# A change to a kernel

A Trainium2 kernel in raw Bass. Each change is traced through the code before it is run; then its result is given, and at the end why.

## The inputs

From the reference program:

~~~python
D_MODEL = 1024
BATCH = 1
SEQ = 512
DEPTH = 1
A_HEADS = 4
A_QK_DIM = 64
A_V_DIM = 128
A_WIDTH = A_HEADS * A_V_DIM
B_WIDTH = 512
B_CONV = 3
C_HEADDIM = 64
C_WIDTH = 512
C_HEADS = C_WIDTH // C_HEADDIM
C_GROUPS = 2
C_HPG = C_HEADS // C_GROUPS
C_STATE = 128
C_CONV = 4
C_CONV_CH = C_WIDTH + 2 * C_GROUPS * C_STATE
DT_MIN = 1e-3
DT_MAX = 1e-1
D_HEADS = 4
D_HEAD_DIM = 128
D_WIDTH = D_HEADS * D_HEAD_DIM
Q_BLOCK = 128
N_BRANCH = 4
BRANCH_WIDTH = 512
CHUNK = 64
D_FF = 2816
FFN_CONV = 3
EPS = 1e-6
NEG = -1e30
SPLITS = (A_HEADS * A_QK_DIM, A_HEADS * A_QK_DIM, A_WIDTH, A_WIDTH, A_HEADS, A_HEADS,
          B_WIDTH, B_WIDTH, B_WIDTH,
          C_WIDTH, C_CONV_CH, C_HEADS,
          D_WIDTH, D_WIDTH, D_WIDTH,
          N_BRANCH * D_MODEL)
P_IN = sum(SPLITS)
SPLIT_POINTS = tuple(int(v) for v in np.cumsum(SPLITS)[:-1])
kernel_name = 'hybrid_gated_mlstm_shortconv_ssd_stickbreak'
_drawn_inputs = setup_inputs
def setup_inputs(seed: int = 0) -> dict:
    key = jax.random.key(seed)
    ks = jax.random.split(key, 22)
    f32 = jnp.float32
    def nrm(k, shape, scale):
        return jax.random.normal(k, shape, f32) * scale
    def gain(k, shape):
        return 1.0 + 0.1 * jax.random.normal(k, shape, f32)
    dt0 = jnp.exp(jax.random.uniform(ks[9], (DEPTH, C_HEADS), f32, math.log(DT_MIN), math.log(DT_MAX)))
    return {
        'x': nrm(ks[0], (BATCH, SEQ, D_MODEL), 1.0),
        'mix_norm_g': gain(ks[1], (DEPTH, D_MODEL)),
        'w_in': nrm(ks[2], (DEPTH, D_MODEL, P_IN), D_MODEL ** -0.5),
        'a_igate_b': nrm(ks[3], (DEPTH, A_HEADS), 0.1),
        'a_fgate_b': jnp.linspace(3.0, 6.0, A_HEADS, dtype=f32)[None, :] + nrm(ks[4], (DEPTH, A_HEADS), 0.1),
        'a_norm_g': gain(ks[5], (DEPTH, A_WIDTH)),
        'b_conv_w': nrm(ks[6], (DEPTH, B_CONV, B_WIDTH), B_CONV ** -0.5),
        'c_conv_w': nrm(ks[7], (DEPTH, C_CONV, C_CONV_CH), C_CONV ** -0.5),
        'c_conv_b': nrm(ks[8], (DEPTH, C_CONV_CH), 0.02),
        'c_dt_bias': jnp.log(jnp.expm1(dt0)),
        'c_a_log': jnp.log(jax.random.uniform(ks[10], (DEPTH, C_HEADS), f32, 1.0, 16.0)),
        'c_d_skip': gain(ks[11], (DEPTH, C_HEADS)),
        'c_norm_g': gain(ks[12], (DEPTH, C_WIDTH)),
        'w_lift': nrm(ks[13], (DEPTH, N_BRANCH, BRANCH_WIDTH, D_MODEL), BRANCH_WIDTH ** -0.5),
        'w_out': nrm(ks[14], (DEPTH, D_MODEL, D_MODEL), D_MODEL ** -0.5),
        'ffn_norm_g': gain(ks[15], (DEPTH, D_MODEL)),
        'w_up': nrm(ks[16], (DEPTH, D_MODEL, 2 * D_FF), D_MODEL ** -0.5),
        'ffn_conv_w': nrm(ks[17], (DEPTH, FFN_CONV, 2 * D_FF), FFN_CONV ** -0.5),
        'ffn_conv_b': nrm(ks[18], (DEPTH, 2 * D_FF), 0.02),
        'w_down': nrm(ks[19], (DEPTH, D_FF, D_MODEL), D_FF ** -0.5),
        'final_norm_g': gain(ks[20], (D_MODEL,)),
    }
def setup_inputs(seed=0):
    import zlib
    import numpy as np
    out = dict(_drawn_inputs(seed))
    spreads = {}
    factors = {'a_igate_b': 8.0, 'c_conv_b': 5.022, 'ffn_conv_b': 4.88}
    for name, (base, spread) in spreads.items():
        noise = np.random.default_rng([zlib.crc32(name.encode()), seed]).standard_normal(out[name].shape)
        drawn = base * np.exp(spread * noise) if base else spread * noise
        out[name] = jnp.asarray(drawn.astype(out[name].dtype))
    for name, factor in factors.items():
        out[name] = (out[name] * factor).astype(out[name].dtype)
    return out
~~~

## The kernel

This version passes the check below. Parts that the changes do not touch are left out, as marked.

~~~python
from contextlib import ExitStack
import numpy as np
import concourse.bass as bass
from concourse import mybir
ALU = mybir.AluOpType
ACT = mybir.ActivationFunctionType
F32 = mybir.dt.float32
F32R = mybir.dt.float32r
P = 128
T = 512
D = 1024
KD = D // P
FF = 2816
NFF = FF // P
NB = T // P
BLK_W = [T - P * j for j in range(NB)]
BLK_O = [sum(BLK_W[:j]) for j in range(NB)]
PACK = sum(BLK_W)
EPS = 1e-6
NEG = -1e30
LINE = 512
A_HEADS, C_HEADS, D_HEADS = 4, 8, 4
A_SCALE = 64 ** -0.5
D_SCALE = 128 ** -0.5
U_DQ, U_DK, U_DV = 0, 4, 8
U_SMALL = 12
U_AQ, U_AK, U_AV, U_AO = 13, 15, 17, 21
U_XBC, U_GL_D, U_Z, U_B = 25, 33, 45, 49
U_GL_A, U_GL_B, U_GL_C = 61, 73, 85
U_OUT = 97
U_UP = U_OUT + KD
U_DOWN = U_UP + 2 * NFF
N_STREAM = U_DOWN
DOWN_K = [6, 6, 5, 5]
DOWN_K0 = [0, 6, 12, 17]
N_UNITS = U_DOWN + 4 * KD
RING = 4
GL = {U_GL_D: 0, U_GL_A: 1, U_GL_B: 0, U_GL_C: 1}
D_AT = [12 + 4 * h for h in range(D_HEADS)]
A_AT = [33 + 4 * h for h in range(A_HEADS)]
C_T = 52
C_AT = [C_T + 2 + 5 * (h // 2) + 2 * (h % 2) for h in range(C_HEADS)]
C_Y = [C_AT[2 * p + 1] + 2 for p in range(4)]
C_SQ = C_Y[3] + 2
V_MIX, V_FFN, V_FIN, V_AG = 0, 8, 16, 24
V_BCW, V_CCW, V_CCB, V_CNG, V_DSK = 28, 40, 72, 80, 84
V_FCW = 88
N_VEC = V_FCW + 4 * 2 * NFF
# ... lines 49 to 54 left out
        elif u in (U_DV + 1, U_DV + 3, U_AV + 1, U_AV + 3):
# ... lines 56 to 63 left out
def build(nc, w_stream, w_down, xT, vecs, rowsm, outT):
# ... lines 65 to 70 left out
        for _ in range(n):
            counts[who] += 1
            order.append((who, counts[who]))
    PEEL = 4
# ... lines 75 to 81 left out
    UPS = 2 * NFF - PEEL
    DOWN_READ = DVE0 + UPS
    DOWN_BANK = [(TILES0 + BANK0 + q) % 4 for q in range(2)]
    TH = T // 2
    def toks(e):
        return slice(e * TH, e * TH + TH)
    def gb(o):
        return GB[bank_of[o]]
    ctx = ExitStack()
    base = 16512
    def at(name, shape, dt, offset):
        return nc.alloc_sbuf_tensor_at(name, shape, dt, offset=offset)
    class Map:
        def __init__(self, offset):
            self.at = offset
        def put(self, name, shape, dt=F32):
            size = 4 * int(np.prod(shape[1:]))
            t = at(name, shape, dt, self.at)
            self.at += (size + 31) // 32 * 32
            return t
    m = Map(base)
    raw = m.put("raw", [P, RING, 1024])
    w_hi = m.put("w_hi", [P, RING, 1024], F32R)
    w_lo = m.put("w_lo", [P, RING, 1024], F32R)
# ... lines 106 to 114 left out
    vec = m.put("vec", [P, N_VEC])
    fcw = vec[:, V_FCW:N_VEC].rearrange("p (t c) -> p t c", c=4)
    fin_g = vec[:, V_FIN:V_FIN + KD].rearrange("p (k one) -> p k one", one=1)
    rsm = m.put("rsm", [40, 4])
    cst = m.put("cst", [P, 4])
    m.at = base + (m.at - base + LINE - 1) // LINE * LINE
# ... lines 121 to 125 left out
    m.at = G0 + 3 * 4 * 4 * T
# ... lines 127 to 134 left out
    zy = m.put("zy", [P, 4, T])
    xbc = m.put("xbc", [P, 8, T])
    stg = m.put("stg", [P, 2, T])
    nmb = m.put("nmb", [P, T])
    enb = m.put("enb", [P, T])
    Y1 = m.at
    y_hi1 = m.put("y_hi1", [P, 4, T], F32R)
    y_lo1 = m.put("y_lo1", [P, 4, T], F32R)
    assert m.at <= 229344, m.at
    y_hi, y_lo = (y_hi0, y_hi1), (y_lo0, y_lo1)
    g = Map(G0)
    dq, dk, dv = (g.put(n, [P, 4, T]) for n in ("dq", "dk", "dv"))
    x_in = at("x_in", [P, KD, T], F32, C0 + 4 * 4 * T)
    aq = at("aq", [P, A_HEADS, T], F32, C0)
    g = Map(Y1)
    negm = g.put("negm", [P, T])
    g_sp = g.put("g_sp", [40, T])
    g_ab = g.put("g_ab", [40, T])
    g_x = g.put("g_x", [40, T])
    g_row = g.put("g_row", [P, T])
    g_nm = g.put("g_nm", [4, 2, T])
    g_i = g.put("g_i", [4, T])
    g = Map(C0 + 4 * 4 * T)
    a_run = g.put("a_run", [40, PACK])
    g_one = g.put("g_one", [40, T])
# ... lines 160 to 175 left out
    assert g.at <= 229344
    x1 = at("x1", [P, KD, T], F32, C0 + 5 * 4 * T)
    assert C0 + 5 * 4 * T >= G0 + 4 * T * (8 + NFF + 2) and Y1 >= C0 + 13 * 4 * T
    x_n2 = at("x_n2", [P, KD, T], F32, A0)
    assert G0 + 4 * T * (8 + 2) <= A0 and A0 + 4 * T * KD <= C0
    x2 = at("x2", [P, KD, T], F32, base + 3 * RING * 4096)
    GB = [ctx.enter_context(nc.psum_tensor(f"gb{i}", [P, T], F32)) for i in range(4)]
    X = [ctx.enter_context(nc.psum_tensor(f"xb{i}", [P, T], F32)) for i in range(4)]
    O_LAST, O_SUM = (GB[DOWN_BANK[1]], X[1]), (X[0], X[2])
    scr = nc.dram_tensor("scr_rows", [8, T], F32).ap()
    scr_x = nc.dram_tensor("scr_x", [P, KD, T], F32).ap()
    scr_a = nc.dram_tensor("scr_a", [8, PACK], F32).ap()
    names = """raw0 raw1 raw2 raw3 x0 x1 x2 x3 x4 x5 x6 x7 vec_loaded rsm_loaded built filled masks masks_r
        hi_ready lo_ready unit_done psum_read_dve psum_read_act act_own dve_own
        xg_hi xg_ready n1_sqr n1_acc n1_sum n1_rstd n1_xn n1_hi xn_ready
        merged_put merged_hi merged_ready
        d_scores d_masked d_soft_in d_soft d_sp_hi d_sp_lo d_suffix d_expo d_weights d_out d_hi d_lo
        g_log g_rows g_en g_trans g_cols rows_out a_out
        a_nm a_en a_arg a_dec a_scores a_w a_wsum a_numden a_h a_sq a_sum a_rstd a_y a_hi a_lo
        b_hi b_lo x_tap z_made
        c_trans c_xdt c_cb c_cbm c_abc c_arg c_dec c_w c_y c_z c_sq c_acc c_sum c_rstd c_fin c_hi c_lo
        x_again x1_out x1_back wo_hi wo_xg_ready wo_sq wo_acc n2_sum n2_rstd n2_xn n2_hi n2_ready
        f_tap f_tap1 f_conv f_silu f_h f_hi f_lo o_sq o_gain o_acc o_last o_sum o_rstd o_fin o_fin_pool
        out_stored""".split()
    S = {n: ctx.enter_context(nc.semaphore(n)) for n in names}
    block = ctx.enter_context(nc.Block())
    FIN_POOL = (2, 5, 7)
    FIN_DVE = (0, 1, 3, 4, 6)
    def gain(v, k):
        return vec[:, v + k:v + k + 1]
    def mg(k):
        return (y_hi0[:, k, :], y_lo0[:, k, :]) if k < 4 else (xn_hi[:, k, :], xn_lo[:, k, :])
    def x1g(k):
        return (xn_hi[:, k, :], xn_lo[:, k, :]) if k < 4 else (y_hi1[:, k - 4, :], y_lo1[:, k - 4, :])
    def merged_at(s):
        return {U_GL_C + 4: (0, 1), U_GL_C + 7: (2, 3), U_OUT - 1: (4, 5), U_OUT: (6, 7)}.get(s, ())
    N2_AT = {1: (0, 1, 2), 2: (3, 4, 5, 6, 7), 3: ()}
    def blk(j):
        return slice(BLK_O[j], BLK_O[j] + BLK_W[j])
    def diag(j):
        return slice(BLK_O[j], BLK_O[j] + P)
    @block.sync
    def _(sp):
        for k in range(KD):
            sp.dma_start(x_in[:, k, :], xT[:, k, :]).then_inc(S[f"x{k}"], 16)
            for r in {0: (0, 1), KD - 1: (2, 3)}.get(k, ()):
                sp.dma_start(raw[:, r, :], w_stream[r]).then_inc(S[f"raw{r}"], 16)
        with sp.Fori(1, U_DOWN // RING) as i:
            for r in range(RING):
                sp.wait_ge(S["lo_ready"], RING * i - RING + r + 1)
                sp.dma_start(raw[:, r, :], w_stream[RING * i + r]).then_inc(S[f"raw{r}"], 16)
        r = 0
        sp.wait_ge(S["lo_ready"], U_DOWN - RING)
        sp.dma_start(raw[:, r, :], w_stream[U_DOWN - 1]).then_inc(S[f"raw{r}"], 16)
        for q in range(4 * KD):
            u = U_DOWN + q
            sp.wait_ge(S["lo_ready"], u - RING + 1)
            n = DOWN_K[q % 4] * P
            sp.dma_start(raw[:, u % RING, 0:n], w_down[q][:, 0:n]).then_inc(S[f"raw{u % RING}"], 16)
        for e in range(2):
            for k in range(KD):
                if k in FIN_POOL:
                    sp.wait_ge(S["o_fin_pool"], len(FIN_POOL) * e + FIN_POOL.index(k) + 1)
                else:
                    sp.wait_ge(S["o_fin"], len(FIN_DVE) * e + FIN_DVE.index(k) + 1)
                sp.dma_start(outT[:, k, toks(e)], x2[:, k, toks(e)]).then_inc(S["out_stored"], 16)
        sp.wait_ge(S["out_stored"], 16 * 2 * KD)
    @block.gpsimd
    def _(pool):
        pool.dma_start(rsm[:], rowsm).then_inc(S["rsm_loaded"], 16)
        pool.memset(ones[:], 1.0).then_inc(S["built"], 1)
        pool.memset(cst[:, 0:1], 1.0).then_inc(S["built"], 1)
        pool.memset(cst[:, 1:2], EPS).then_inc(S["built"], 1)
        for k in range(KD):
            pool.wait_ge(S["n1_sqr"], k + 1)
            sq = (nmb, enb)[k % 2]
            if k == 0:
                ins = pool.tensor_copy(stg[:, 0, :], sq[:])
            else:
                ins = pool.tensor_tensor(stg[:, 0, :], stg[:, 0, :], sq[:], ALU.add)
            ins.then_inc(S["n1_acc"], 1)
            pool.wait_ge(S["n1_acc"], k + 1)
        pool.wait_ge(S["n1_rstd"], 1)
        for k in range(KD):
            pool.tensor_tensor(x_in[:, k, :], x_in[:, k, :], stg[:, 1, :], ALU.mult).then_inc(S["n1_xn"], 1)
        pool.memset(ident[:], 0.0).then_inc(S["filled"], 1)
        pool.memset(tri[:], 1.0).then_inc(S["filled"], 1)
        pool.memset(causal[:], 1.0).then_inc(S["filled"], 1)
        pool.wait_ge(S["filled"], 3)
        pool.affine_select(out=ident[:], in_=ident[:], compare_op=ALU.not_equal, fill=1.0, base=0,
                           pattern=[[-1, P]], channel_multiplier=1).then_inc(S["masks"], 1)
        pool.affine_select(out=tri[:], in_=tri[:], compare_op=ALU.is_ge, fill=0.0, base=0,
                           pattern=[[-1, P]], channel_multiplier=1).then_inc(S["masks"], 1)
        pool.affine_select(out=causal[:], in_=causal[:], compare_op=ALU.is_ge, fill=0.0, base=0,
                           pattern=[[1, P]], channel_multiplier=-1).then_inc(S["masks"], 1)
        pool.wait_ge(S["unit_done"], U_DV)
        pool.memset(negm[:], 0.0).then_inc(S["filled"], 1)
        pool.memset(g_x[:], 0.0).then_inc(S["masks"], 1)
        pool.memset(g_row[:], 0.0).then_inc(S["masks"], 1)
        for h in range(A_HEADS):
            z0 = 64 * (1 - h % 2)
            pool.wait_ge(S["masks"], 5 + h)
            pool.memset(aq[z0:z0 + 64, h, :], 0.0).then_inc(S["masks"], 1)
        pool.wait_ge(S["masks"], 9)
        pool.wait_ge(S["filled"], 4)
        pool.affine_select(out=negm[:], in_=negm[:], compare_op=ALU.is_ge, fill=NEG, base=-1,
                           pattern=[[1, T]], channel_multiplier=-1).then_inc(S["masks"], 1)
        pool.wait_ge(S["xn_ready"], KD)
        pool.memset(g_one[:], 1.0).then_inc(S["masks"], 1)
        pool.wait_ge(S["g_rows"], 1)
        pool.wait_ge(S["g_en"], 1)
# ... lines 287 to 290 left out
        for h in range(A_HEADS):
            if h:
                pool.wait_ge(S["a_arg"], 4 * h)
            pool.dma_start(nmb[:], scr[h:h + 1, :].to_broadcast([P, T])).then_inc(S["a_nm"], 16)
            if h:
                pool.wait_ge(S["a_h"], h)
            pool.dma_start(enb[:], scr[4 + h:5 + h, :].to_broadcast([P, T])).then_inc(S["a_en"], 16)
        for h in range(C_HEADS):
            if h:
# ... lines 300 to 303 left out
        pool.wait_ge(S["c_lo"], 4)
        pool.dma_start(x1[:], xT).then_inc(S["x_again"], 16)
        pool.wait_ge(S["psum_read_dve"], DVE0 - PEEL)
        pool.dma_start(scr_x, x1[:]).then_inc(S["x1_out"], 16)
        pool.wait_ge(S["n2_rstd"], 1)
        for k in range(KD):
            pool.tensor_tensor(x_n2[:, k, :], x1[:, k, :], f_rs[:], ALU.mult).then_inc(S["n2_xn"], 1)
        pool.wait_ge(S["x1_out"], 16)
        pool.wait_ge(S["unit_done"], U_DOWN)
        pool.dma_start(x2[:], scr_x).then_inc(S["x1_back"], 16)
        for e in range(2):
            pool.wait_ge(S["o_rstd"], e + 1)
# ... lines 316 to 319 left out
    def _(pe):
        def gemm(out, r, c0, rhs, ks, kk0=0, kstep=1, first=True, last_=True):
            for n, k in enumerate(ks):
                lo, hi = c0 + n * P, c0 + n * P + P
                for q, (w, x) in enumerate(((w_hi, 0), (w_hi, 1), (w_lo, 0))):
                    ins = pe.matmul(out, w[:, r, lo:hi], rhs(k)[x], start=(first and n == 0 and q == 0),
                                    stop=(last_ and n == len(ks) - 1 and q == 2))
            return ins
        def xn(k):
            return xn_hi[:, k, :], xn_lo[:, k, :]
        def xg(k):
            return y_hi[k // 4][:, k % 4, :], y_lo[k // 4][:, k % 4, :]
        def bank_free(o):
            before = [p for p in range(o) if bank_of[p] == bank_of[o]]
            if before:
                who, n = order[before[-1]]
                pe.wait_ge(S[f"psum_read_{who}"], n)
        def unit(u):
            o = first_tile[u]
            n = made[u][0]
            pe.wait_ge(S["lo_ready"], u + 1)
            if U_DV <= u < U_DV + 4 or U_AV <= u < U_AV + 4:
                half = (u - (U_DV if u < U_DV + 4 else U_AV)) % 2
                for tb in range(NB):
                    if half == 0 and tb % 2 == 0:
                        bank_free(o + tb // 2)
                    out = gb(o + tb // 2)[:, 256 * (tb % 2):256 * (tb % 2) + 256]
                    for k in range(4):
                        c = k * 256
                        for q, (x, w) in enumerate(((xn_hi, w_hi), (xn_lo, w_hi), (xn_hi, w_lo))):
                            ins = pe.matmul(out, x[:, 4 * half + k, tb * P:tb * P + P], w[:, u % RING, c:c + 256],
                                            start=(half == 0 and k == 0 and q == 0 and tb % 2 == 0),
                                            stop=(half == 1 and k == 3 and q == 2), skip_group_check=True)
                ins.then_inc(S["unit_done"], 1)
                return
            for q in range(n):
                bank_free(o + q)
            gl = [g for g in GL if g <= u < g + 12]
            if gl and (u - gl[0]) % 3 == 2:
                s = GL[gl[0]]
                def yk(k):
                    return y_hi[s][:, k, :], y_lo[s][:, k, :]
                for q in range(2):
                    ins = gemm(gb(o + q)[:, :], u % RING, q * T, yk, range(4))
            elif u == U_SMALL:
                for k in range(KD):
                    for q, (w, x) in enumerate(((w_hi, 0), (w_hi, 1), (w_lo, 0))):
                        ins = pe.matmul(gb(o)[0:96, :], w[:, u % RING, P * k:P * k + 96], xn(k)[x],
                                        start=(k == 0 and q == 0), stop=(k == KD - 1 and q == 2))
            else:
                ins = gemm(gb(o)[:, :], u % RING, 0, xg if u < U_DV else xn, range(KD))
            ins.then_inc(S["unit_done"], 1)
        pe.wait_ge(S["built"], 1)
        for _ in range(12):
            pe.matmul(X[3][:, 0:P], ones[:], ones[:], start=True, stop=True)
        for k in range(KD):
            pe.wait_ge(S["xg_ready"], k + 1)
            for u in (0, 1):
                if k == 0:
                    pe.wait_ge(S["lo_ready"], u + 1)
                ins = gemm(GB[u][:, :], u, k * P, xg, [k], first=(k == 0), last_=(k == KD - 1))
        ins.then_inc(S["unit_done"], 2)
        for u in range(U_OUT):
            for gfirst, need, cnt in ((U_GL_D, "d_lo", 4), (U_GL_A, "a_lo", 4), (U_GL_B, "b_lo", 4),
                                      (U_GL_C, "c_lo", 4)):
                if u == gfirst + 2:
                    pe.wait_ge(S[need], cnt)
            if u == U_DV:
                pe.wait_ge(S["xn_ready"], KD)
            if u >= 2:
                unit(u)
            if u == 2:
                pe.wait_ge(S["n1_acc"], KD)
                pe.wait_ge(S["built"], 3)
                pe.matmul(X[0][:, :], ones[:], stg[:, 0, :], start=True, stop=True).then_inc(S["n1_sum"], 1)
            if u == 22:
                pe.wait_ge(S["g_rows"], 1)
                pe.wait_ge(S["d_lo"], 2)
                for j in range(NB):
                    ins = pe.transpose(GB[3][:, j * P:j * P + P], g_row[:, j * P:j * P + P], ident[:])
                ins.then_inc(S["g_trans"], 1)
            if u in D_AT:
                h = D_AT.index(u)
                if h == 0:
                    pe.wait_ge(S["masks"], 10)
                    pe.wait_ge(S["psum_read_dve"], order[first_tile[U_SMALL] - 1][1])
                else:
                    pe.wait_ge(S["d_expo"], h)
# ... lines 408 to 422 left out
            if u - 3 in D_AT:
                h = D_AT.index(u - 3)
                if h == 0:
                    pe.wait_ge(S["masks_r"], 2)
                pe.wait_ge(S["d_sp_lo"], h + 1)
                for j in range(NB):
# ... lines 429 to 454 left out
            if u - 4 in A_AT:
# ... lines 456 to 459 left out
                else:
                    pe.wait_ge(S["a_rstd"], h)
                pe.matmul(GB[3][:, :], ones[:], t1[:, T:2 * T], start=True, stop=True).then_inc(S["a_sum"], 1)
            if u == C_T:
                pe.wait_ge(S["z_made"], 8)
# ... lines 465 to 490 left out
            if u == C_SQ + 2:
                pe.wait_ge(S["c_acc"], 1)
                pe.wait_ge(S["a_rstd"], 4)
                pe.matmul(GB[3][:, :], ones[:], t0[:, 0:T], start=True, stop=True).then_inc(S["c_sum"], 1)
        for u in range(U_OUT, U_UP):
            pe.wait_ge(S["lo_ready"], u + 1)
            bank_free(first_tile[u])
            for k in range(KD):
                if u == U_OUT:
                    pe.wait_ge(S["merged_ready"], k + 1)
                ins = gemm(gb(first_tile[u])[:, :], u % RING, k * P, mg, [k], first=(k == 0), last_=(k == KD - 1))
            ins.then_inc(S["unit_done"], 1)
        for u in range(U_UP, U_UP + PEEL):
            pe.wait_ge(S["lo_ready"], u + 1)
            bank_free(first_tile[u])
            for k in range(KD):
# ... lines 507 to 511 left out
                ins = gemm(gb(first_tile[u])[:, :], u % RING, k * P, x1g, [k], first=(k == 0), last_=(k == KD - 1))
            ins.then_inc(S["unit_done"], 1)
        with pe.Fori(0, UPS // 4) as i:
            for q in range(4):
                pe.wait_ge(S["lo_ready"], U_UP + PEEL + 4 * i + q + 1)
                pe.wait_ge(S["psum_read_dve"], DVE0 - 3 + 4 * i + q)
                for k in range(KD):
                    if q == 0:
                        pe.wait_ge(S["n2_ready"], k + 1)
                    ins = gemm(GB[(TILES0 + BANK0 + q) % 4][:, :], (U_UP + q) % RING, k * P, mg, [k], first=(k == 0),
                               last_=(k == KD - 1))
                ins.then_inc(S["unit_done"], 1)
        def hk(k):
            return h_hi[:, k, :], h_lo[:, k, :]
        def down(i, t):
            for q in range(4):
                pe.wait_ge(S["lo_ready"], U_DOWN + 8 * i + 4 * t + q + 1)
                if q == 0:
                    pe.wait_ge(S["psum_read_dve"], DOWN_READ - 1 + 2 * i + t)
                if t == 0:
                    pe.wait_ge(S["f_lo"], DOWN_K0[q] + DOWN_K[q])
                gemm(GB[DOWN_BANK[t]][:, :], (U_DOWN + q) % RING, 0, hk, range(DOWN_K0[q], DOWN_K0[q] + DOWN_K[q]),
                     first=(q == 0), last_=(q == 3)).then_inc(S["unit_done"], 1)
        with pe.Fori(0, KD // 2 - 1) as i:
            for t in range(2):
                down(i, t)
        down(KD // 2 - 1, 0)
        def last_sum(e):
            pe.wait_ge(S["o_acc"], KD - 1)
            pe.matmul(O_SUM[e][:, 0:TH], ones[:], f_ac[:, toks(e)], start=True, stop=False)
            pe.wait_ge(S["o_sq"], KD + e)
            pe.matmul(O_SUM[e][:, 0:TH], ones[:], f_sq[:, toks(e)], start=False, stop=True).then_inc(S["o_sum"], 1)
        for e in range(2):
            def hk_half(k):
                return h_hi[:, k, toks(e)], h_lo[:, k, toks(e)]
            for q in range(4):
                pe.wait_ge(S["lo_ready"], N_UNITS - 4 + q + 1)
                if e == 0 and q == 0:
                    pe.wait_ge(S["psum_read_dve"], DOWN_READ + KD - 2)
# ... lines 551 to 557 left out
    def _(act):
        own = [0]
        EXP_LN, SIGMOID, SILU = "natural_log_exp_and_others", "sigmoid_and_others", "silu_and_others"
        loaded = [None]
        def table(name):
            if loaded[0] != name:
                act.preload_act_table_set(name)
                loaded[0] = name
        def link(ins):
            own[0] = own[0] + 1
            ins.then_inc(S["act_own"], 1)
            act.wait_ge(S["act_own"], own[0])
        def hi(u, r, rep, n=1024):
            act.wait_ge(S[f"raw{r}"], 16 * rep + 16)
            act.activation(w_hi[:, r, 0:n], raw[:, r, 0:n], ACT.Copy).then_inc(S["hi_ready"], 1)
        def rstd(out, summed, n):
            table(EXP_LN)
            link(act.activation(out, summed, ACT.Ln, bias=cst[:, 1:2], scale=1.0 / n))
            return act.activation(out, out, ACT.Exp, scale=-0.5)
        act.dma_start(vec[:], vecs).then_inc(S["vec_loaded"], 16)
        table(EXP_LN)
        act.wait_ge(S["vec_loaded"], 16)
        def square(k):
            if k >= 2:
                act.wait_ge(S["n1_acc"], k - 1)
            act.activation((nmb, enb)[k % 2][:], x_in[:, k, :], ACT.Square).then_inc(S["n1_sqr"], 1)
        for k in range(KD):
            act.wait_ge(S[f"x{k}"], 16)
            act.activation(y_hi[k // 4][:, k % 4, :], x_in[:, k, :], ACT.Identity, scale=gain(V_MIX, k))\
                .then_inc(S["xg_hi"], 1)
            if k == 0:
                hi(0, 0, 0)
                hi(1, 1, 0)
            if k < 4:
                square(k)
        for r in (2, 3):
            hi(r, r, 0)
            square(2 * r)
            square(2 * r + 1)
        act.wait_ge(S["built"], 3)
        act.wait_ge(S["n1_sum"], 1)
        rstd(stg[:, 1, :], X[0][:, :], D).then_inc(S["n1_rstd"], 1)
        def evac(u):
            if made[u][0] == 0:
                return
            o = first_tile[u]
            ps = gb(o)
            if U_AO <= u < U_AO + 4:
                table(SIGMOID)
                act.activation(ao[:, u - U_AO, :], ps[:, :], ACT.Sigmoid).then_inc(S["psum_read_act"], 1)
            elif U_Z <= u < U_Z + 4:
                if u == U_Z:
                    act.wait_ge(S["a_scores"], NB * A_HEADS)
                table(SILU)
                act.activation(zy[:, u - U_Z, :], ps[:, :], ACT.Silu).then_inc(S["psum_read_act"], 1)
            elif U_XBC <= u < U_XBC + 8:
                c = u - U_XBC
                if c == 0:
                    act.wait_ge(S["a_out"], 16)
                    act.wait_ge(S["psum_read_dve"], order[first_tile[U_DV]][1])
                if c >= 2:
                    act.wait_ge(S["z_made"], c - 1)
                table(SILU)
                act.activation(stg[:, c % 2, :], ps[:, :], ACT.Identity, bias=vec[:, V_CCB + c:V_CCB + c + 1],
                               scale=vec[:, V_CCW + 4 * c + 3:V_CCW + 4 * c + 4]).then_inc(S["x_tap"], 1)
                for b in (c - 1, c) if c == 7 else (c - 1,) if c else ():
                    if b == 4:
                        act.wait_ge(S["d_suffix"], NB * D_HEADS)
                    act.wait_ge(S["psum_read_dve"], order[first_tile[U_XBC + b]][1])
                    act.activation(xbc[:, b, :], stg[:, b % 2, :], ACT.Silu).then_inc(S["z_made"], 1)
            for g in GL:
                if g <= u < g + 12 and (u - g) % 3 < 2:
                    n = list(GL).index(g) * 4 + (u - g) // 3
                    if n == 0:
                        act.wait_ge(S["d_lo"], 4)
                    q = (u - g) % 3
                    table(SIGMOID)
                    if 1 <= n < 5:
                        act.wait_ge(S["psum_read_dve"], order[first_tile[U_GL_D + 3 * (n - 1) + 2] + q][1])
                    elif n >= 5:
                        act.wait_ge(S["merged_put"], 2 * (n - 5) + q + 1)
                    act.activation(gate[:, q, :], ps[:, :], ACT.Sigmoid).then_inc(S["psum_read_act"], 1)
        for u in range(U_OUT):
            act.wait_ge(S["unit_done"], u + 1)
            hi(u + RING, u % RING, (u + RING) // RING)
            s = u + 1
# ... lines 644 to 654 left out
            if s == 9:
                act.wait_ge(S["masks"], 3)
                act.activation(tri_r[:], tri[:], ACT.Copy).then_inc(S["masks_r"], 1)
                act.activation(ones_r[:], ones[:], ACT.Copy).then_inc(S["masks_r"], 1)
            if s - 5 in D_AT:
                h = D_AT.index(s - 5)
                act.wait_ge(S["d_out"], h + 1)
                act.activation(y_hi[0][:, h, :], GB[3][:, :], ACT.Copy).then_inc(S["d_hi"], 1)
            if s - 1 in D_AT:
                h = D_AT.index(s - 1)
# ... lines 665 to 671 left out
            if s - 2 in D_AT:
                h = D_AT.index(s - 2)
                act.wait_ge(S["d_soft"], h + 1)
                act.activation(sp_hi[:], t1[:], ACT.Copy).then_inc(S["d_sp_hi"], 1)
            if s == 14:
                table(EXP_LN)
# ... lines 678 to 680 left out
                act.activation(g_ab[:], g_ab[:], ACT.Ln, bias=cst[0:40, 0:1]).then_inc(S["g_log"], 1)
                act.activation(rsm[32:40, 3:4], rsm[32:40, 2:3], ACT.Exp).then_inc(S["g_log"], 1)
            if s == 20:
                table(EXP_LN)
# ... lines 685 to 691 left out
            if s - 4 in A_AT:
                h = A_AT.index(s - 4)
                act.wait_ge(S["a_h"], h + 1)
                act.activation(t1[:, T:2 * T], t1[:, 0:T], ACT.Square).then_inc(S["a_sq"], 1)
            if s - 5 in A_AT:
                h = A_AT.index(s - 5)
# ... lines 698 to 702 left out
            if s - 6 in A_AT:
                h = A_AT.index(s - 6)
                act.wait_ge(S["a_y"], 2 * h + 2)
                act.activation(y_hi[1][:, h, :], t1[:, 0:T], ACT.Copy).then_inc(S["a_hi"], 1)
            if U_B <= s - 1 < U_B + 12 and (s - 1 - U_B) % 3 == 2:
                c = (s - 1 - U_B) // 3
# ... lines 709 to 733 left out
            for k in merged_at(s):
                act.wait_ge(S["merged_put"], 2 * KD + k + 1)
                act.activation(mg(k)[0], merged[:, k, :], ACT.Copy).then_inc(S["merged_hi"], 1)
        for k in range(KD):
            u = U_OUT + k
            act.wait_ge(S["unit_done"], u + 1)
            hi(u + RING, u % RING, (u + RING) // RING)
            act.wait_ge(S["psum_read_dve"], order[first_tile[u]][1])
            act.activation(x1g(k)[0], x1[:, k, :], ACT.Identity, scale=gain(V_FFN, k)).then_inc(S["wo_hi"], 1)
            if k:
                act.wait_ge(S["wo_acc"], k)
            act.activation(f_sq[:], x1[:, k, :], ACT.Square).then_inc(S["wo_sq"], 1)
        for q in range(PEEL):
            u = U_UP + q
            side, half = q % 2, q // 2
            if q:
                act.wait_ge(S["unit_done"], u + 1)
                hi(u + RING, u % RING, (u + RING) // RING)
            else:
                table(EXP_LN)
                act.wait_ge(S["n2_sum"], 1)
                rstd(f_rs[:], X[0][:, :], D).then_inc(S["n2_rstd"], 1)
                act.wait_ge(S["unit_done"], u + 1)
                hi(u + RING, u % RING, (u + RING) // RING)
                table(SILU)
            if q:
                for k in N2_AT[q]:
                    act.wait_ge(S["n2_xn"], k + 1)
                    if k == 4:
                        act.wait_ge(S["unit_done"], U_UP)
                    act.activation(mg(k)[0], x_n2[:, k, :], ACT.Identity, scale=gain(V_FFN, k))\
                        .then_inc(S["n2_hi"], 1)
# ... lines 766 to 768 left out
            if side == 1:
                act.wait_ge(S["f_conv"], q)
                act.activation(f_si[:], f_cv[:, half, 0, :], ACT.Silu).then_inc(S["f_silu"], 1)
                act.wait_ge(S["f_h"], half + 1)
                act.activation(h_hi[:, half, :], f_cv[:, half, 1, :], ACT.Copy).then_inc(S["f_hi"], 1)
        def hi_loop(u, r, i, n=1024):
            act.wait_ge(S["unit_done"], u + 1)
            hi(0, r, i, n)
        with act.Fori(0, UPS // 4) as i:
            for q in range(4):
# ... lines 779 to 783 left out
                if side == 1:
                    act.wait_ge(S["psum_read_dve"], DVE0 + 4 * i + q)
                    act.activation(f_si[:], f_cv[:, half, 0, :], ACT.Silu).then_inc(S["f_silu"], 1)
                    act.wait_ge(S["f_h"], pair + 1)
                    act.activation(h_hi[:, pair, :], f_cv[:, half, 1, :], ACT.Copy).then_inc(S["f_hi"], 1)
        def down(i, t):
            for q in range(4):
                hi_loop(U_DOWN + 8 * i + 4 * t + q, (U_DOWN + q) % RING,
                        (U_DOWN + q + RING) // RING + 2 * i + t, DOWN_K[q] * P)
            act.wait_ge(S["psum_read_dve"], DOWN_READ + 2 * i + t + 1)
            act.activation(f_sq[:], x2[:, 2 * i + t, :], ACT.Square).then_inc(S["o_sq"], 1)
            act.activation(x2[:, 2 * i + t, :], x2[:, 2 * i + t, :], ACT.Identity,
                           scale=fin_g[:, 2 * i + t, :]).then_inc(S["o_gain"], 1)
            act.wait_ge(S["o_acc"], 2 * i + t + 1)
# ... lines 798 to 802 left out
        for e in range(2):
            act.wait_ge(S["psum_read_dve"], DOWN_READ + KD + e)
            act.activation(f_sq[:, toks(e)], x2[:, KD - 1, toks(e)], ACT.Square).then_inc(S["o_sq"], 1)
            act.activation(x2[:, KD - 1, toks(e)], x2[:, KD - 1, toks(e)], ACT.Identity,
                           scale=fin_g[:, KD - 1, :]).then_inc(S["o_gain"], 1)
# ... lines 808 to 810 left out
    def _(dve):
        own = [0]
        def link(ins):
            own[0] = own[0] + 1
            ins.then_inc(S["dve_own"], 1)
            dve.wait_ge(S["dve_own"], own[0])
        def lo(u, r, n=1024):
            dve.wait_ge(S["hi_ready"], u + 1)
            dve.tensor_tensor(w_lo[:, r, 0:n], raw[:, r, 0:n], w_hi[:, r, 0:n].bitcast(F32), ALU.subtract)\
                .then_inc(S["lo_ready"], 1)
        def split_lo(out, x, high):
            return dve.tensor_tensor(out, x, high.bitcast(F32), ALU.subtract)
        def split_gain(out, x, v, k, high):
            return dve.scalar_tensor_tensor(out=out, in0=x, scalar=gain(v, k), in1=high.bitcast(F32),
                                            op0=ALU.mult, op1=ALU.subtract)
        dve.wait_ge(S["vec_loaded"], 16)
        for k in range(KD):
            dve.wait_ge(S["xg_hi"], k + 1)
            split_gain(y_lo[k // 4][:, k % 4, :], x_in[:, k, :], V_MIX, k, y_hi[k // 4][:, k % 4, :])\
                .then_inc(S["xg_ready"], 1)
            if k == 0:
                lo(0, 0)
                lo(1, 1)
        for r in (2, 3):
            lo(r, r)
        def evac(u):
            n = made[u][0]
            if n == 0:
                return
            o = first_tile[u]
            ps = gb(o)
            def read(ins):
                ins.then_inc(S["psum_read_dve"], 1)
            if u < U_DK:
                if u == 0:
                    dve.wait_ge(S["n1_rstd"], 1)
                read(dve.scalar_tensor_tensor(out=dq[:, u, :], in0=ps[:, :], scalar=D_SCALE, in1=stg[:, 1, :],
# ... lines 848 to 855 left out
            elif u == U_SMALL:
                dve.wait_ge(S["masks"], 5)
                dve.wait_ge(S["rsm_loaded"], 16)
                link(dve.tensor_scalar(g_i[:], ps[0:4, :], rsm[0:4, 0:1], None, ALU.add))
                link(dve.tensor_scalar(g_x[0:4, :], ps[32:36, :], rsm[0:4, 1:2], -1.0, ALU.add, ALU.mult))
                dve.tensor_scalar(g_x[32:40, :], ps[64:72, :], rsm[32:40, 1:2], None, ALU.add)\
                    .then_inc(S["psum_read_dve"], 1)
            elif U_AQ <= u < U_AK:
                dve.wait_ge(S["masks"], 9)
                for q in range(2):
                    z0 = 64 * q
                    ins = dve.tensor_scalar(aq[z0:z0 + 64, 2 * (u - U_AQ) + q, :], ps[z0:z0 + 64, :], A_SCALE,
                                            None, ALU.mult)
                read(ins)
            elif U_AK <= u < U_AV:
                read(dve.tensor_copy(ak[:, u - U_AK, :], ps[:, :]))
            elif U_XBC <= u < U_XBC + 8:
                c = u - U_XBC
                w = stg[:, c % 2, :]
                dve.wait_ge(S["x_tap"], c + 1)
                for back in (1, 2, 3):
                    tap = V_CCW + 4 * c + 3 - back
                    ins = dve.scalar_tensor_tensor(out=w[:, back:T], in0=ps[:, 0:T - back],
                                                   scalar=vec[:, tap:tap + 1], in1=w[:, back:T],
                                                   op0=ALU.mult, op1=ALU.add)
                    if back < 3:
                        link(ins)
                read(ins)
            elif U_B <= u < U_B + 12:
                c, what = (u - U_B) // 3, (u - U_B) % 3
                if what == 0:
# ... lines 887 to 923 left out
        for u in range(U_OUT):
            if u < U_OUT - 1:
                lo(u + RING, u % RING)
            else:
                dve.wait_ge(S["unit_done"], u + 1)
            s = u + 1
            if s - 4 in D_AT:
# ... lines 931 to 936 left out
            if 2 <= u < 2 + KD // 2:
                for k in (2 * u - 4, 2 * u - 3):
                    dve.wait_ge(S["n1_hi"], k + 1)
                    split_gain(xn_lo[:, k, :], x_in[:, k, :], V_MIX, k, xn_hi[:, k, :]).then_inc(S["xn_ready"], 1)
            if s - 1 in D_AT:
                h = D_AT.index(s - 1)
                if h == 0:
                    dve.wait_ge(S["masks"], 10)
                if h:
                    dve.wait_ge(S["d_weights"], h)
# ... lines 947 to 950 left out
            if s - 2 in D_AT:
                h = D_AT.index(s - 2)
                dve.wait_ge(S["d_soft_in"], h + 1)
                dve.scalar_tensor_tensor(out=t1[:], in0=t0[:], scalar=0.0, in1=t1[:], op0=ALU.max,
                                         op1=ALU.add).then_inc(S["d_soft"], 1)
                dve.wait_ge(S["d_sp_hi"], h + 1)
                split_lo(sp_lo[:], t1[:], sp_hi[:]).then_inc(S["d_sp_lo"], 1)
            if s - 5 in D_AT:
                h = D_AT.index(s - 5)
                dve.wait_ge(S["d_hi"], h + 1)
                split_lo(y_lo[0][:, h, :], GB[3][:, :], y_hi[0][:, h, :]).then_inc(S["d_lo"], 1)
            if s == 15:
                dve.wait_ge(S["g_log"], 2)
                dve.wait_ge(S["masks"], 11)
                link(dve.scalar_tensor_tensor(out=g_sp[:], in0=g_x[:], scalar=0.0, in1=g_ab[:], op0=ALU.max,
                                              op1=ALU.add))
# ... lines 967 to 1173 left out
        def down(i, t):
            k = 2 * i + t
            for q in range(4):
                lo(U_DOWN + RING + 4 * k + q, (U_DOWN + q) % RING, DOWN_K[q] * P)
            dve.wait_ge(S["unit_done"], U_DOWN + 4 * k + 4)
            dve.tensor_tensor(x2[:, k, :], GB[DOWN_BANK[t]][:, :], x2[:, k, :], ALU.add)\
                .then_inc(S["psum_read_dve"], 1)
            dve.wait_ge(S["o_sq"], k + 1)
            dve.tensor_tensor(f_ac[:], f_ac[:], f_sq[:], ALU.add).then_inc(S["o_acc"], 1)
            dve.wait_ge(S["o_acc"], k + 1)
# ... lines 1184 to 1199 left out
    def slabs(w):
        k, n = w.shape
        return np.ascontiguousarray(w.reshape(k // P, P, n).transpose(1, 0, 2)).reshape(P, -1)
    c = np.cumsum([0, 256, 256, 512, 512, 4, 4, 512, 512, 512, 512, 1024, 8, 512, 512, 512, 4096])
    (aq, ak, av, ao, ai, af, bb, bc, bx, cz, cx, cdt, sq, sk, sv, gt) = [w_in[:, c[n]:c[n + 1]] for n in range(16)]
    stream = np.zeros((N_STREAM, P, 1024), np.float32)
    def put(u, w, width=P):
        for n in range(w.shape[1] // width):
            stream[u + n] = slabs(w[:, n * width:(n + 1) * width])
    def put_tokens(u, w):
        for n in range(2):
            s = slabs(w[:, 256 * n:256 * n + 256])
            stream[u + 2 * n], stream[u + 2 * n + 1] = s[:, :1024], s[:, 1024:]
# ... lines 1213 to 1239 left out
    def cols(v):
        v = v.reshape(-1, v.shape[-1] // P, P)
        return v.transpose(2, 1, 0)
    vec = np.zeros((P, N_VEC), np.float32)
# ... lines 1244 to 1263 left out
def kernel(**inputs):
    import concourse.bacc as bacc
    from concourse.bass_utils import run_bass_kernel_spmd
    nc = bacc.Bacc("TRN2", target_bir_lowering=False, num_devices=1)
    arrays = lay_out(inputs)
    aps = [nc.dram_tensor(n, a.shape, mybir.dt.from_np(a.dtype), kind="ExternalInput").ap()
           for n, a in arrays.items()]
    out = nc.dram_tensor("outT", (P, KD, T), F32, kind="ExternalOutput").ap()
    build(nc, *aps, out)
    r = run_bass_kernel_spmd(nc, [arrays], core_ids=[0])
    got = r.results[0]["outT"]
    return np.ascontiguousarray(got.transpose(2, 1, 0)).reshape(1, T, D)
~~~

## The check

Each version is built for the chip and then run in the instruction-level simulator with its race detector on. The run must end, and the outputs must be finite and agree with the reference within bounds. A version can fail by a data race, a semaphore race, a deadlock, NaN or inf, wrong values, a read of memory that it has not written, or a refusal by the build. The simulator fills memory that was never written with NaN and refuses most reads of bytes that still belong to an earlier tile.

## Change 1, to the kernel above

~~~diff
--- before.py
+++ after.py
@@ -19,6 +19,8 @@
 EPS = 1e-6
 NEG = -1e30
 LINE = 512
+SLICE = [(0, 128), (128, 384), (384, 1024)]
+SLICE_OF = [0, 1, 1, 2, 2, 2, 2, 2]
 A_HEADS, C_HEADS, D_HEADS = 4, 8, 4
 A_SCALE = 64 ** -0.5
 D_SCALE = 128 ** -0.5
@@ -144,6 +146,7 @@
     y_hi, y_lo = (y_hi0, y_hi1), (y_lo0, y_lo1)
     g = Map(G0)
     dq, dk, dv = (g.put(n, [P, 4, T]) for n in ("dq", "dk", "dv"))
+    sq1 = at("sq1", [P, KD, T], F32, base + 3 * RING * 4096)
     x_in = at("x_in", [P, KD, T], F32, C0 + 4 * 4 * T)
     aq = at("aq", [P, A_HEADS, T], F32, C0)
     g = Map(Y1)
@@ -185,7 +188,7 @@
     scr = nc.dram_tensor("scr_rows", [8, T], F32).ap()
     scr_x = nc.dram_tensor("scr_x", [P, KD, T], F32).ap()
     scr_a = nc.dram_tensor("scr_a", [8, PACK], F32).ap()
-    names = """raw0 raw1 raw2 raw3 x0 x1 x2 x3 x4 x5 x6 x7 vec_loaded rsm_loaded built filled masks masks_r
+    names = """raw0 raw1 raw2 raw3 x0 x1 x2 x3 x4 x5 x6 x7 head0 head1 head_hi head_lo vec_loaded vec_rest rsm_loaded built filled masks masks_r
         hi_ready lo_ready unit_done psum_read_dve psum_read_act act_own dve_own
         xg_hi xg_ready n1_sqr n1_acc n1_sum n1_rstd n1_xn n1_hi xn_ready
         merged_put merged_hi merged_ready
@@ -218,8 +221,9 @@
     def _(sp):
         for k in range(KD):
             sp.dma_start(x_in[:, k, :], xT[:, k, :]).then_inc(S[f"x{k}"], 16)
-            for r in {0: (0, 1), KD - 1: (2, 3)}.get(k, ()):
-                sp.dma_start(raw[:, r, :], w_stream[r]).then_inc(S[f"raw{r}"], 16)
+        for r in (2, 3):
+            sp.dma_start(raw[:, r, :], w_stream[r]).then_inc(S[f"raw{r}"], 16)
+        sp.dma_start(vec[:, V_BCW:], vecs[:, V_BCW:]).then_inc(S["vec_rest"], 16)
         with sp.Fori(1, U_DOWN // RING) as i:
             for r in range(RING):
                 sp.wait_ge(S["lo_ready"], RING * i - RING + r + 1)
@@ -242,19 +246,10 @@
         sp.wait_ge(S["out_stored"], 16 * 2 * KD)
     @block.gpsimd
     def _(pool):
-        pool.dma_start(rsm[:], rowsm).then_inc(S["rsm_loaded"], 16)
         pool.memset(ones[:], 1.0).then_inc(S["built"], 1)
         pool.memset(cst[:, 0:1], 1.0).then_inc(S["built"], 1)
         pool.memset(cst[:, 1:2], EPS).then_inc(S["built"], 1)
-        for k in range(KD):
-            pool.wait_ge(S["n1_sqr"], k + 1)
-            sq = (nmb, enb)[k % 2]
-            if k == 0:
-                ins = pool.tensor_copy(stg[:, 0, :], sq[:])
-            else:
-                ins = pool.tensor_tensor(stg[:, 0, :], stg[:, 0, :], sq[:], ALU.add)
-            ins.then_inc(S["n1_acc"], 1)
-            pool.wait_ge(S["n1_acc"], k + 1)
+        pool.dma_start(rsm[:], rowsm).then_inc(S["rsm_loaded"], 16)
         pool.wait_ge(S["n1_rstd"], 1)
         for k in range(KD):
             pool.tensor_tensor(x_in[:, k, :], x_in[:, k, :], stg[:, 1, :], ALU.mult).then_inc(S["n1_xn"], 1)
@@ -372,12 +367,20 @@
         pe.wait_ge(S["built"], 1)
         for _ in range(12):
             pe.matmul(X[3][:, 0:P], ones[:], ones[:], start=True, stop=True)
+        def head(u, k, w, x, first, last_):
+            return pe.matmul(GB[u][:, :], w[:, u, k * P:k * P + P], xg(k)[x], start=first, stop=last_)
         for k in range(KD):
+            n = SLICE_OF[k]
+            pe.wait_ge(S["xg_hi"], k + 1)
+            for u in (0, 1):
+                pe.wait_ge(*((S["hi_ready"], u + 1) if n == 2 else (S["head_hi"], 2 * n + u + 1)))
+                head(u, k, w_hi, 0, k == 0, False)
+            for u in (0, 1):
+                pe.wait_ge(*((S["lo_ready"], u + 1) if n == 2 else (S["head_lo"], 2 * n + u + 1)))
+                head(u, k, w_lo, 0, False, False)
             pe.wait_ge(S["xg_ready"], k + 1)
             for u in (0, 1):
-                if k == 0:
-                    pe.wait_ge(S["lo_ready"], u + 1)
-                ins = gemm(GB[u][:, :], u, k * P, xg, [k], first=(k == 0), last_=(k == KD - 1))
+                ins = head(u, k, w_hi, 1, False, k == KD - 1)
         ins.then_inc(S["unit_done"], 2)
         for u in range(U_OUT):
             for gfirst, need, cnt in ((U_GL_D, "d_lo", 4), (U_GL_A, "a_lo", 4), (U_GL_B, "b_lo", 4),
@@ -386,12 +389,15 @@
                     pe.wait_ge(S[need], cnt)
             if u == U_DV:
                 pe.wait_ge(S["xn_ready"], KD)
-            if u >= 2:
+            if u >= 2 and u != 3:
                 unit(u)
-            if u == 2:
-                pe.wait_ge(S["n1_acc"], KD)
+            if u == 3:
+                pe.wait_ge(S["lo_ready"], u + 1)
+                gemm(GB[u][:, :], u, 0, xg, range(4), last_=False)
+                pe.wait_ge(S["n1_acc"], 1)
                 pe.wait_ge(S["built"], 3)
                 pe.matmul(X[0][:, :], ones[:], stg[:, 0, :], start=True, stop=True).then_inc(S["n1_sum"], 1)
+                gemm(GB[u][:, :], u, 4 * P, xg, range(4, KD), first=False).then_inc(S["unit_done"], 1)
             if u == 22:
                 pe.wait_ge(S["g_rows"], 1)
                 pe.wait_ge(S["d_lo"], 2)
@@ -568,32 +574,42 @@
             ins.then_inc(S["act_own"], 1)
             act.wait_ge(S["act_own"], own[0])
         def hi(u, r, rep, n=1024):
-            act.wait_ge(S[f"raw{r}"], 16 * rep + 16)
+            act.wait_ge(S[f"raw{r}"], 16 * rep + (0 if r < 2 else 16))
             act.activation(w_hi[:, r, 0:n], raw[:, r, 0:n], ACT.Copy).then_inc(S["hi_ready"], 1)
         def rstd(out, summed, n):
             table(EXP_LN)
             link(act.activation(out, summed, ACT.Ln, bias=cst[:, 1:2], scale=1.0 / n))
             return act.activation(out, out, ACT.Exp, scale=-0.5)
-        act.dma_start(vec[:], vecs).then_inc(S["vec_loaded"], 16)
+        act.dma_start(vec[:, 0:V_BCW], vecs[:, 0:V_BCW]).then_inc(S["vec_loaded"], 16)
+        for lo_, hi_ in SLICE:
+            for u in (0, 1):
+                act.dma_start(raw[:, u, lo_:hi_], w_stream[u][:, lo_:hi_]).then_inc(S[f"head{u}"], 16)
         table(EXP_LN)
+        def head(u, n):
+            c = slice(*SLICE[n])
+            act.wait_ge(S[f"head{u}"], 16 * n + 16)
+            act.activation(w_hi[:, u, c], raw[:, u, c], ACT.Copy)\
+                .then_inc(S["hi_ready" if n == 2 else "head_hi"], 1)
+        def square(k):
+            act.activation(sq1[:, k, :], x_in[:, k, :], ACT.Square).then_inc(S["n1_sqr"], 1)
+        head(0, 0)
         act.wait_ge(S["vec_loaded"], 16)
-        def square(k):
-            if k >= 2:
-                act.wait_ge(S["n1_acc"], k - 1)
-            act.activation((nmb, enb)[k % 2][:], x_in[:, k, :], ACT.Square).then_inc(S["n1_sqr"], 1)
         for k in range(KD):
             act.wait_ge(S[f"x{k}"], 16)
             act.activation(y_hi[k // 4][:, k % 4, :], x_in[:, k, :], ACT.Identity, scale=gain(V_MIX, k))\
                 .then_inc(S["xg_hi"], 1)
             if k == 0:
-                hi(0, 0, 0)
-                hi(1, 1, 0)
-            if k < 4:
-                square(k)
-        for r in (2, 3):
-            hi(r, r, 0)
-            square(2 * r)
-            square(2 * r + 1)
+                head(1, 0)
+            elif k < 3:
+                head(0, k)
+                head(1, k)
+            else:
+                square(k - 3)
+        hi(2, 2, 0)
+        square(5)
+        square(6)
+        hi(3, 3, 0)
+        square(7)
         act.wait_ge(S["built"], 3)
         act.wait_ge(S["n1_sum"], 1)
         rstd(stg[:, 1, :], X[0][:, :], D).then_inc(S["n1_rstd"], 1)
@@ -613,6 +629,7 @@
             elif U_XBC <= u < U_XBC + 8:
                 c = u - U_XBC
                 if c == 0:
+                    act.wait_ge(S["vec_rest"], 16)
                     act.wait_ge(S["a_out"], 16)
                     act.wait_ge(S["psum_read_dve"], order[first_tile[U_DV]][1])
                 if c >= 2:
@@ -823,16 +840,30 @@
         def split_gain(out, x, v, k, high):
             return dve.scalar_tensor_tensor(out=out, in0=x, scalar=gain(v, k), in1=high.bitcast(F32),
                                             op0=ALU.mult, op1=ALU.subtract)
+        def head(u, n):
+            c = slice(*SLICE[n])
+            dve.wait_ge(*((S["hi_ready"], u + 1) if n == 2 else (S["head_hi"], 2 * n + u + 1)))
+            dve.tensor_tensor(w_lo[:, u, c], raw[:, u, c], w_hi[:, u, c].bitcast(F32), ALU.subtract)\
+                .then_inc(S["lo_ready" if n == 2 else "head_lo"], 1)
+        head(0, 0)
+        head(1, 0)
         dve.wait_ge(S["vec_loaded"], 16)
         for k in range(KD):
             dve.wait_ge(S["xg_hi"], k + 1)
             split_gain(y_lo[k // 4][:, k % 4, :], x_in[:, k, :], V_MIX, k, y_hi[k // 4][:, k % 4, :])\
                 .then_inc(S["xg_ready"], 1)
-            if k == 0:
-                lo(0, 0)
-                lo(1, 1)
-        for r in (2, 3):
-            lo(r, r)
+            if 1 <= k < 3:
+                head(0, k)
+                head(1, k)
+        lo(2, 2)
+        dve.wait_ge(S["n1_sqr"], 4)
+        link(dve.tensor_tensor(sq1[:, 0:2, :], sq1[:, 0:2, :], sq1[:, 2:4, :], ALU.add))
+        dve.wait_ge(S["n1_sqr"], 6)
+        link(dve.tensor_tensor(sq1[:, 0:2, :], sq1[:, 0:2, :], sq1[:, 4:6, :], ALU.add))
+        lo(3, 3)
+        dve.wait_ge(S["n1_sqr"], KD)
+        link(dve.tensor_tensor(sq1[:, 0:2, :], sq1[:, 0:2, :], sq1[:, 6:8, :], ALU.add))
+        dve.tensor_tensor(stg[:, 0, :], sq1[:, 0, :], sq1[:, 1, :], ALU.add).then_inc(S["n1_acc"], 1)
         def evac(u):
             n = made[u][0]
             if n == 0:
@@ -871,6 +902,8 @@
                 read(dve.tensor_copy(ak[:, u - U_AK, :], ps[:, :]))
             elif U_XBC <= u < U_XBC + 8:
                 c = u - U_XBC
+                if c == 0:
+                    dve.wait_ge(S["vec_rest"], 16)
                 w = stg[:, c % 2, :]
                 dve.wait_ge(S["x_tap"], c + 1)
                 for back in (1, 2, 3):
~~~

### Trace

1. The diff, hunk by hunk.
- Adds `SLICE` (128, 256 and 640 columns) and `SLICE_OF`.
- Adds `sq1`, [P, 8, 512] F32, at `base + 3 * RING * 4096`.
- Adds semaphores `head0 head1 head_hi head_lo vec_rest`.
- sync: drops the loads of units 0 and 1, keeps 2 and 3, and adds a `vec` tail load on `vec_rest`.
- gpsimd: drops the accumulation into `stg[:, 0, :]` and moves the `rsm` load behind the memsets.
- PE: new `head` loop for units 0 and 1 into GB[0], GB[1]; unit 3 is split around the `n1_sum` matmul.
- ACT: `hi` waits 16 less for r < 2; six slice DMAs on `head0`/`head1`; `head`, `square` and their order change.
- DVE: `head`, then the `sq1` sums up to `n1_acc`.
- ACT and DVE: a wait on `vec_rest` at XBC's c == 0.

2. Slices and columns. `SLICE_OF` sends k=0 to columns 0..128, k=1,2 to 128..384 and k=3..7 to 384..1024. PE reads `w[:, u, k * P:k * P + P]`: k=2 takes 256..384, k=7 takes 896..1024. Each lies inside its slice, so the shapes close.

3. Counts of `head_hi`, `hi_ready` and the lo pair. ACT issues head(0,0), then at k=0 head(1,0), at k=1 head(0,1) and head(1,1): `head_hi` 1, 2, 3, 4. At k=2 it issues head(0,2) and head(1,2): `hi_ready` 1, 2. The consumers wait `2 * n + u + 1` = 1, 2, 3, 4, then `u + 1`. DVE follows the same order, giving `head_lo` 1..4 and `lo_ready` 1, 2, then lo(2,2) and lo(3,3) give 3 and 4. Each of these semaphores has one producing engine, in order. They agree.

4. Later `raw0`/`raw1` counts. The first increment on `raw0` is now the reload for unit 4. `hi(4, 0, 1)` waits `16 * rep + (0 if r < 2 else 16)` = 16, which is that load; unit 5 is alike, and unit 6 on raw2 waits 32 after loads of units 2 and 6. At the tail, unit 148 has r=0, rep=37, wait 592: loads 4, 8, ..., 148 number 37. It matches. The reload into slot 0 waits `lo_ready` 1, given by head(0,2) after the earlier slices on DVE, and DVE waited for ACT's reads. Reuse is ordered.

5. Do the slice loads deliver what their waits claim? The lines are
`act.dma_start(raw[:, u, lo_:hi_], ...).then_inc(S[f"head{u}"], 16)`, issued for three slices and both units with no wait between, and then
`act.wait_ge(S[f"head{u}"], 16 * n + 16)`.
For u=0 three DMAs (128, 256 and 640 columns) are in flight on one semaphore, and the waits are at 16, 32 and 48. The Trainium skill's page on DMA says that a DMA's 16 is counted by up to 16 engines that finish independently, and that with two DMAs in flight on one semaphore a wait for the first multiple can pass before the first DMA has landed, since the second's early increments fill the count.
Here 14 engines of slice 0 plus 2 of slice 1 reach 16. Then `act.activation(w_hi[:, u, c], raw[:, u, c], ACT.Copy)` of head(0,0) reads columns 0..128 while some partitions are still being written. The wait at 32 has the same fault against slice 2; only the 48 is exact.
Is there another order? All six come from the ACT queue, and the same page says completion is not FIFO per issuing engine. Nothing printed waits between them. For contrast, `x0`..`x7` give each of eight in-flight loads its own semaphore, and each `raw{r}` has one load in flight because the next waits for `lo_ready`. This stays open: different increments can meet the waits at 16 and 32.

6. `sq1` memory. It is 16384 bytes directly after `w_lo`, the same place as `x2`. What lies there is in the lines left out (106 to 114), so the aliased name cannot be given. Its readers are DVE's sums: `n1_sqr` 4 covers squares 0..3, 6 covers 4 and 5, and KD the rest. ACT's order is square(0..4) at k=3..7, then 5, 6 after hi(2), then 7. Each read is covered, and `link` orders the chained DVE sums. Anything later that writes there after `n1_rstd` is ordered through `n1_acc` and `n1_sum`.

7. `stg[:, 0, :]` and `x_in`. DVE's last sum increments `n1_acc` once; PE waits 1 and reads it. The only printed waits on larger values of `n1_acc` were the removed ones. Pool rewrites `x_in` after `n1_rstd`, which follows `n1_sum` and `n1_acc`, hence after DVE's split reads and all eight squares. It closes.

8. Deadlock around unit 3. PE waits `lo_ready` 4 for unit 3; DVE gives it after `n1_sqr` 6; ACT gives those before hi(3,3,0), which waits only `raw3`. DVE then waits for square 7, issued by ACT after hi(3). PE's X[0] matmul waits `n1_acc`; ACT waits `n1_sum` after that. No cycle. X[0] is a different bank from `GB[3]`, so its start flag leaves the open group alone. `bank_free` is skipped for unit 3; for the first four units the banks would be fresh, though `bank_of` is left out.

9. PE head flags. GB[u] starts at k=0 with w_hi and the high part; then w_lo and the low part accumulate, and the last stops at k=7. `xg_hi` guards the first two, `xg_ready` the third. The three products match the old ones in sum.

10. `vec` in two loads. Columns 0..28 come on `vec_loaded` and cover the gains V_MIX, V_FFN, V_FIN and V_AG. Printed uses above 28 begin at XBC, where both ACT and DVE wait `vec_rest` 16 at c == 0. That single DMA has its own semaphore, and its bytes are disjoint from the first part. `rsm` still has its wait at `U_SMALL`.

11. Weighing. Counts, flags, memory reuse and cycles close. The remaining fault is step 5: three unordered DMAs increment `head0` (and likewise `head1`) while waits at 16 and 32 sit in the middle. It comes at the first weight slice, before any other new wait. A stale slice would also be a data race on `raw`, but the immediate cause is a wait that different increments can meet. The forecast is a semaphore race, with a residual chance that completions on one queue are taken as ordered.

Verdict before the run: it fails with a semaphore race (chance of passing: 14 in 100).

### Result

The version failed with a semaphore race.

~~~text
SemaphoreRace: Activation (I-4312) waits for semaphore $112 head0 >= 16, which can be met by Activation (I-4304) (incremented it to 16) and also by Activation (I-4308) (incremented it to 48): on hardware the wait may pass after either.
~~~

## Trying a fix

Step 5 of the trace found this fault. The wait `head0 >= 16` (I-4312) is `head(0, 0)`'s; of the three `head0` DMAs, I-4304 is the one reported at 16 and I-4308 the one at 48. `head1` has the same slip. Each slice of each unit needs its own semaphore.

~~~diff
--- before.py
+++ after.py
@@ -189,5 +189,6 @@
     scr_x = nc.dram_tensor("scr_x", [P, KD, T], F32).ap()
     scr_a = nc.dram_tensor("scr_a", [8, PACK], F32).ap()
-    names = """raw0 raw1 raw2 raw3 x0 x1 x2 x3 x4 x5 x6 x7 head0 head1 head_hi head_lo vec_loaded vec_rest rsm_loaded built filled masks masks_r
+    names = """raw0 raw1 raw2 raw3 x0 x1 x2 x3 x4 x5 x6 x7 head0_0 head0_1 head0_2 head1_0 head1_1 head1_2
+        head_hi head_lo vec_loaded vec_rest rsm_loaded built filled masks masks_r
         hi_ready lo_ready unit_done psum_read_dve psum_read_act act_own dve_own
         xg_hi xg_ready n1_sqr n1_acc n1_sum n1_rstd n1_xn n1_hi xn_ready
@@ -582,11 +583,11 @@
             return act.activation(out, out, ACT.Exp, scale=-0.5)
         act.dma_start(vec[:, 0:V_BCW], vecs[:, 0:V_BCW]).then_inc(S["vec_loaded"], 16)
-        for lo_, hi_ in SLICE:
+        for n, (lo_, hi_) in enumerate(SLICE):
             for u in (0, 1):
-                act.dma_start(raw[:, u, lo_:hi_], w_stream[u][:, lo_:hi_]).then_inc(S[f"head{u}"], 16)
+                act.dma_start(raw[:, u, lo_:hi_], w_stream[u][:, lo_:hi_]).then_inc(S[f"head{u}_{n}"], 16)
         table(EXP_LN)
         def head(u, n):
             c = slice(*SLICE[n])
-            act.wait_ge(S[f"head{u}"], 16 * n + 16)
+            act.wait_ge(S[f"head{u}_{n}"], 16)
             act.activation(w_hi[:, u, c], raw[:, u, c], ACT.Copy)\
                 .then_inc(S["hi_ready" if n == 2 else "head_hi"], 1)
~~~

Each of the six slice loads now has a semaphore that receives one increment of 16, so a wait at 16 can be met by that load alone. The printed list grows from 125 to 129 names; with `head0`, its thirteenth, at $112, the last would be near $228, below 256. The residual risk is a fault hidden so far: the left-out tensors under `sq1`, or the skipped `bank_free` of unit 3. Both looked ordered, so passing is likely. Chance of passing: 85 in 100.

The patched version passed the check.

The run confirms that six semaphores, each with one load, close the race, and the check found no other fault behind it; the version was not run on a chip. The patch cures the fault and gives up no overlap: all six loads are still issued without a wait between them. It costs four more semaphores. The forecast guessed at the left-out tensors under `sq1` and the bank of unit 3, and the run bears it out in the simulator.

## Why change 1 failed

The Trainium skill's DMA page decides the case: a DMA's 16 is made of separate engine completions, so when DMAs in flight share a semaphore, a wait on an early multiple can pass before the first has landed. A chip would be exposed too: the page reports such stale reads on trn2. Before the change, units 0 and 1 each had one whole-slot load on `raw0` or `raw1`, and each reload waited for `lo_ready`.

The trace in hindsight. The forecast of the trace was right, and step 5 decided it. The message confirms the wait at 16 on `head0`; `head1` has the same form, though the message does not name it.

Step 6 rested on left-out lines for what lies under `sq1`, and step 8 on the left-out `bank_of`; step 10 covers only the printed uses of `vec`. The patched version keeps the `sq1` placement, the split of unit 3 and the `vec_rest` waits unchanged, so its pass settles those doubts as far as the simulator goes.

To carry over. When several loads are issued without waits between them, as when a change splits one load, check that no two in flight share a semaphore whose intermediate multiple of 16 is waited on.
